# A change to a kernel

A Trainium2 kernel in Tile. Each change is traced through the code before it is run; then its result is given, and at the end why.

## The inputs

From the reference program:

~~~python
D_MODEL = 1024
BATCH = 1
SEQ = 2048
DEPTH = 1
HEAD_DIM = 64
N_Q_HEADS = 8
N_KV_HEADS = 2
GQ = N_Q_HEADS // N_KV_HEADS
WINDOW = 128
BLOCK = 128
ROPE_THETA = 10000.0
D_A = N_Q_HEADS * HEAD_DIM
D_KV = N_KV_HEADS * HEAD_DIM
CHUNK = 128
N_GROUPS = 4
D_B = D_MODEL // 2
GROUP_W = D_B // N_GROUPS
EPS = 1e-6
NEG = -1e30
SPLIT_SIZES = [D_A, D_KV, D_KV, D_A,
               D_B, D_B, D_B,
               2 * D_MODEL]
SPLIT_IDX = [int(s) for s in np.cumsum(SPLIT_SIZES)[:-1]]
D_IN = int(sum(SPLIT_SIZES))
kernel_name = "hybrid_swa_sink_gmlp_gated_block"
_drawn_inputs = setup_inputs
def setup_inputs(seed: int = 0) -> dict:
    key = jax.random.key(seed)
    ks = jax.random.split(key, 18)
    f32 = jnp.float32
    nrm = lambda k, shape, s: jax.random.normal(k, shape, f32) * s
    x = jax.random.normal(ks[0], (BATCH, SEQ, D_MODEL), f32)
    c = jax.random.normal(ks[1], (BATCH, D_MODEL), f32)
    positions = jnp.broadcast_to(jnp.arange(SEQ, dtype=jnp.int32), (BATCH, SEQ))
    return {
        "x": x,
        "c": c,
        "positions": positions,
        "w_ada": nrm(ks[2], (DEPTH, D_MODEL, 3 * D_MODEL), 0.5 * D_MODEL ** -0.5),
        "b_ada": nrm(ks[3], (DEPTH, 3 * D_MODEL), 0.02),
        "g_pre": 1.0 + nrm(ks[4], (DEPTH, D_MODEL), 0.05),
        "g_post": 1.0 + nrm(ks[5], (DEPTH, D_MODEL), 0.05),
        "w_in": nrm(ks[6], (DEPTH, D_MODEL, D_IN), D_MODEL ** -0.5),
        "sinks": nrm(ks[7], (DEPTH, N_Q_HEADS), 1.0),
        "ln_v_g": 1.0 + nrm(ks[8], (DEPTH, D_B), 0.05),
        "ln_v_b": nrm(ks[9], (DEPTH, D_B), 0.02),
        "w_s": nrm(ks[10], (DEPTH, N_GROUPS, CHUNK, CHUNK), CHUNK ** -0.5),
        "b_s": 1.0 + nrm(ks[11], (DEPTH, N_GROUPS, CHUNK), 0.1),
        "w_proj_a": nrm(ks[12], (DEPTH, D_A, D_MODEL), D_A ** -0.5),
        "w_proj_b": nrm(ks[13], (DEPTH, D_B, D_MODEL), D_B ** -0.5),
        "w_out": nrm(ks[14], (DEPTH, D_MODEL, D_MODEL), D_MODEL ** -0.5),
    }
def setup_inputs(seed=0):
    import zlib
    import numpy as np
    out = dict(_drawn_inputs(seed))
    spreads = {}
    factors = {'g_post': 3.502, 'sinks': 37.504, 'ln_v_g': 8.0, 'ln_v_b': 35.317, 'b_s': 2.746}
    for name, (base, spread) in spreads.items():
        noise = np.random.default_rng([zlib.crc32(name.encode()), seed]).standard_normal(out[name].shape)
        drawn = base * np.exp(spread * noise) if base else spread * noise
        out[name] = __import__('jax').numpy.asarray(drawn.astype(out[name].dtype))
    for name, factor in factors.items():
        out[name] = (out[name] * factor).astype(out[name].dtype)
    return out
~~~

## The kernel

This version passes the check below. Parts that the changes do not touch are left out, as marked.

~~~python
import math
from contextlib import ExitStack
import concourse.bass as bass
import concourse.tile as tile
from concourse import mybir
from concourse._compat import with_exitstack
F32 = mybir.dt.float32
F32R = mybir.dt.float32r
I32 = mybir.dt.int32
AF = mybir.ActivationFunctionType
ALU = mybir.AluOpType
AX = mybir.AxisListType
P = 128
D = 1024
KT = D // P
SEQ = 2048
NG = 4
TG = 512
NS = 2
NT = 1024
NB = SEQ // P
NEG = -1e30
EPS = 1e-6
SM = 0.125
MAGIC = 12582912.0
NPAIR = 19
LA = 3
C_C, C_BSH, C_BSC, C_GPRE, C_LNG, C_LNB, C_INV, C_SGN = 0, 8, 16, 24, 32, 36, 40, 41
NCOL = 42
def _pieces(v, bits):
    hi = round(v * 2.0**bits) / 2.0**bits
    return hi, v - hi
TWO_PI = 2.0 * math.pi
D1 = math.remainder(2.0**22, TWO_PI)
D0 = math.remainder(2.0**12, TWO_PI)
D1A, D1B = _pieces(D1, 11)
D0A, D0B = _pieces(D0, 11)
P1, P2 = _pieces(TWO_PI, 11)
BANK = ("X", "W", "Y", "X", "Y", "Z", "Y")
FRESH = (True, True, False, False, False, False, False)
NFIRST = 3
NLAST = 2
@with_exitstack
def hybrid_block(ctx: ExitStack, tc: tile.TileContext, xt, x, wada, wgate, wI, wP, wO,
                 colc, rowc, bs, sinks, ws, pos, consts, mcp, out):
    nc = tc.nc
    act, dve, pool, pe, sp = nc.scalar, nc.vector, nc.gpsimd, nc.tensor, nc.sync
    cp = ctx.enter_context(tc.tile_pool(name="cp", bufs=1))
    wp = ctx.enter_context(tc.tile_pool(name="wp", bufs=1))
    sb = ctx.enter_context(tc.tile_pool(name="sb", bufs=1))
    mp = ctx.enter_context(tc.tile_pool(name="mp", bufs=3))
    pX = ctx.enter_context(tc.tile_pool(name="pX", bufs=1, space=bass.MemoryType.PSUM))
    pb = ctx.enter_context(tc.tile_pool(name="pb", bufs=2, space=bass.MemoryType.PSUM))
    pS = ctx.enter_context(tc.tile_pool(name="pS", bufs=1, space=bass.MemoryType.PSUM))
    uid = [0]
    def nm(s):
        uid[0] += 1
        return f"{s}_{uid[0]}"
    BUFS = {"T": 7, "W": 4, "raw": 6, "S": 4, "e": 6, "m": 4, "x": 8, "q": 3, "v": 1, "P": 2}
    def t2(tag, shape, dt=F32):
        return sb.tile(shape, dt, tag=tag, name=nm(tag), bufs=BUFS[tag])
    def w_new():
        t = wp.tile([P, 2 * 512], F32R, tag="W", name=nm("W"), bufs=BUFS["W"])
        return t.rearrange("p (a b) -> p a b", a=2)
    def T_new(dt=F32R):
        return sb.tile([P, 8 * 512], dt, tag="T", name=nm("T"), bufs=BUFS["T"])
    def flat(tag, dt=F32):
        return t2(tag, [P, 512], dt)
    def const(shape, name, dt=F32):
        return cp.tile(shape, dt, tag=name, name=name)
    def small(n, tag):
        return mp.tile([P, n], F32, tag=tag, name=nm(tag))
    def bank():
        return pb.tile([P, 512], F32, tag="b", name=nm("b"))
    def dram(name, shape):
        return tc.dram_tile(shape, F32, name=name)
    sS = [[dram(f"sS{n}_{i}", [P, 512]) for i in range(4)] for n in range(NPAIR)]
    hT = [[dram(f"hT{p}_{kt}", [P, 512]) for kt in range(4)] for p in range(7)]
    oT = {p: [dram(f"oT{p}_{kt}", [P, 512]) for kt in range(4)] for p in (1, 2, 4, 6)}
    g_s = [[dram(f"g{f}_{i}", [P, TG]) for i in range(4)] for f in range(16)]
    za_s = [dram(f"za{i}", [P, 4, TG]) for i in range(4)]
    ya_s = [dram(f"ya{i}", [P, 4, TG]) for i in range(4)]
    yb_s = [dram(f"yb{i}", [P, 4, TG]) for i in range(4)]
    m_s = [dram(f"m{i}", [P, KT, TG]) for i in range(4)]
    vb_s = [dram(f"vb{i}", [P, 4, TG]) for i in range(4)]
    vn_s = [dram(f"vn{s}", [P, 8, 512]) for s in range(NS)]
# ... lines 87 to 90 left out
    rs_s = dram("rs_s", [1, NT])
    col = const([P, 48], "col")[:, 0:NCOL]
    sp.dma_start(col, colc)
    ones = const([P, P], "ones")
    dve.memset(ones, 1.0)
    wide = ones[:, None, :].broadcast_to([P, 4, P])
    nhalf = const([P, 16], "nhalf")[:, 0:8]
    dve.memset(nhalf, -0.5)
    cst = const([P, 2 * P], "cst")
    act.dma_start(cst, consts)
    ident, mC = cst[:, 0:P], cst[:, P : 2 * P]
    mcpt = const([P, P], "mcpt", I32)
    snk8 = const([P, 16], "snk8")[:, 0:8]
    AS = const([P, 2 * KT], "AS")
    A, SH = AS[:, 0:KT], AS[:, KT : 2 * KT]
    wT = const([P, 4, P], "wT")
    Tt = const([P, 4, P], "Tt")
    BK = {b: pX.tile([P, 512], F32, tag=b, name=f"bank{b}") for b in "XYZW"}
    def pow_rstd(dst, src, scale, eps=EPS):
        n = src.shape[1]
        v = small(n, "pw")
        pool.tensor_scalar(out=v, in0=src, scalar1=scale, scalar2=eps, op0=ALU.mult, op1=ALU.add)
        pool.tensor_tensor(out=dst, in0=v, in1=nhalf[:, :n], op=ALU.pow)
    def sub(o, a, b):
        dve.tensor_tensor(out=o, in0=a, in1=b, op=ALU.subtract)
    def psub(o, a, b, op=ALU.subtract):
        pool.tensor_tensor(out=o, in0=a, in1=b, op=op)
    def add(o, a, b):
        dve.tensor_tensor(out=o, in0=a, in1=b, op=ALU.add)
    def split(src, hi, lo):
        act.copy(hi, src)
        sub(lo, src, hi.bitcast(F32))
    def mm3(o, w, t, kts, start, stop):
        last = kts[-1]
        for kt in kts:
            sl = slice(kt * P, (kt + 1) * P)
            for n, (i, j) in enumerate(((0, 0), (0, 1), (1, 0))):
                pe.matmul(o, w[:, i, sl], t[:, j, kt, :], start=start and kt == kts[0] and n == 0,
                          stop=stop and kt == last and n == 2, skip_group_check=True)
    loads, preps, sums, ready = [], [], [], []
    cur = {"load": 0, "prep": 0, "sum": 0, "cap": 3}
    taken, due = [0], []
    def low_now():
        while due:
            due.pop(0)()
    def fetch_to(k):
        while cur["load"] < len(loads) and loads[cur["load"]][0] <= min(k, cur["cap"]):
            loads[cur["load"]][1]()
            cur["load"] += 1
    def want(n):
        while cur["prep"] < min(n + 1, len(preps)):
            k = cur["prep"]
            fetch_to(k + 4)
            low_now()
            ready.append(w_of(preps[k]()))
            while cur["sum"] < min(k + 2, len(sums)):
                for f in sums[cur["sum"]]:
                    f()
                cur["sum"] += 1
            fetch_to(k + 5)
            cur["prep"] += 1
    def w_get():
        n = taken[0]
        taken[0] += 1
        want(n + LA)
        if n + LA >= len(preps):
            low_now()
        w = ready[n]
        ready[n] = None
        return w
    def w_of(src):
        w = w_new()
        act.copy(w[:, 0, :], src)
        due.append(lambda: sub(w[:, 1, :], src, w[:, 0, :].bitcast(F32)))
        return w
    hooks, slot = {}, [0]
    def later(n, f, post=False):
        hooks.setdefault((slot[0] + n, post), []).append(f)
    def do_hooks(post):
        for f in hooks.pop((slot[0], post), ()):
            f()
    def step(body):
        do_hooks(False)
        body()
        do_hooks(True)
        slot[0] += 1
    def fetch(env, key, src, tag="raw"):
        def f():
            r = flat(tag) if tag != "P" else t2("P", [P, 528])[:, 0:512]
            sp.dma_start(r if len(src.shape) == 2 else r.rearrange("p (a b) -> p a b", a=src.shape[1]), src)
            env[key] = r
        return f
    def combos(env, n, first):
        def keep(i, t):
            if n is not None:
                later(1, lambda: sp.dma_start(sS[n][i], t))
        def s13():
            s1 = env["S1"] = flat("S")
            psub(s1, env["A21"], env["A22"], ALU.add)
            psub(env["A21"], env["A11"], env["A21"])
            keep(0, s1)
            keep(2, env["A21"])
        second = sub if first else psub
        def s2():
            second(env["A11"], env["S1"], env["A11"])
            keep(1, env["A11"])
        def s4():
            low_now()
            second(env["A12"], env["A12"], env["A11"])
            keep(3, env["A12"])
        sums.extend([[], [s13, s2], [], [], [s4], [], []] if first else [[s13], [], [s2], [], [s4], [], []])
        preps.extend([lambda k=k: env[k] for k in ("A11", "S1", "A11", "A12", "A21", "A12", "A22")])
    def stream_fresh(quads, n=None):
        env, at = {}, len(preps)
        first = n is not None and n < NFIRST
        plan = [(0, "A11", "raw"), (1, "A21", "raw"), (1, "A22", ("P", "P", "S")[n] if first else "raw"),
                (3, "A12", "S" if first else "raw")]
        if first:
            plan.append((6, "A22", "raw"))
        for off, key, tag in plan:
            loads.append((at + off, fetch(env, key, quads[key], tag)))
        combos(env, n, first)
    def stream_stored(quads, n):
        env, at = {}, len(preps)
        srcs = (quads["A11"], sS[n][0], sS[n][1], quads["A12"], sS[n][2], sS[n][3], quads["A22"])
        for off, src in enumerate(srcs):
            loads.append((at + off, fetch(env, off, src)))
            preps.append(lambda off=off: env[off])
            sums.append([])
    def wI_quads(n):
        return {k: wI[n, i] for i, k in enumerate(("A11", "A12", "A21", "A22"))}
    def m_quads(s, i):
        a, b = m_s[2 * s], m_s[2 * s + 1]
        ts = slice(i * P, (i + 1) * P)
        return {"A11": a[:, 0:4, ts], "A12": a[:, 4:8, ts], "A21": b[:, 0:4, ts], "A22": b[:, 4:8, ts]}
    def by_product(m):
        lo = len(preps) - 7 * m
        for z in (preps, sums):
            z[lo:] = [z[lo + 7 * i + p] for p in range(7) for i in range(m)]
        mine = [(lo + ((k - lo) % 7) * m + (k - lo) // 7, f) for k, f in loads if k >= lo]
        loads[:] = [z for z in loads if z[0] < lo] + sorted(mine, key=lambda z: z[0])
    def presum(n):
        env, q = {}, wI_quads(n)
        for key in ("A11", "A21", "A22", "A12"):
            fetch(env, key, q[key], "x")()
        def s13():
            env["S1"] = flat("S")
            psub(env["S1"], env["A21"], env["A22"], ALU.add)
            psub(env["A21"], env["A11"], env["A21"])
            store(2, sS[n][0], env["S1"])
            store(2, sS[n][2], env["A21"])
        def s2():
            psub(env["A11"], env["S1"], env["A11"])
            store(2, sS[n][1], env["A11"])
        def s4():
            psub(env["A12"], env["A12"], env["A11"])
            store(2, sS[n][3], env["A12"])
        later(3, s13)
        later(5, s2)
        later(6, s4)
    for n in range(NPAIR - NLAST):
        stream_fresh(wI_quads(n), n)
        if n == NFIRST - 1:
            by_product(NFIRST)
    for n in range(NPAIR - NLAST, NPAIR):
        stream_stored(wI_quads(n), n)
# ... lines 257 to 270 left out
    def t_new():
        return T_new().rearrange("p (a b c) -> p a b c", a=2, b=4)
    def t_load(T, p, n, srcs):
        rs = []
        for src in srcs:
            rs.append(flat("x"))
            sp.dma_start(rs[-1], src)
        def high(k0):
            if k0 == 0:
                T[p] = t_new()
            for kt in (k0, k0 + 1):
                act.copy(T[p][:, 0, kt, :], rs[kt])
        def low(k0):
            for kt in (k0, k0 + 1):
                sub(T[p][:, 1, kt, :], rs[kt], T[p][:, 0, kt, :].bitcast(F32))
        for i in range(2):
            later(n, lambda i=i: high(2 * i), i == 1)
            later(n + 1, lambda i=i: low(2 * i), i == 1)
    class Block:
        def __init__(self, banks, evac, tag="e"):
            self.b, self.evac, self.tag = banks, evac, tag
        def run(self, p, w, T):
            b = self.b
            mm3(b[BANK[p]], w, T[p], range(2), FRESH[p], False)
            do_hooks("mid")
            mm3(b[BANK[p]], w, T[p], range(2, 4), False, True)
            if p == 0:
                if b["W"] is not b["Y"]:
                    self.copy("Y", "X")
            elif p == 1:
                self.wsb = flat(self.tag)
                act.copy(self.wsb, b["W"])
                if b["W"] is b["Y"]:
                    self.copy("Y", "X")
            elif p == 2:
                if b["Z"] is not b["X"]:
                    self.copy("Z", "Y")
            elif p == 3:
                self.evac("11", b["X"], True)
                if b["Z"] is b["X"]:
                    self.copy("Z", "Y")
            elif p == 4:
                c = flat("e")
                add(c, b["Y"], self.wsb)
                self.evac("22", c, False)
            elif p == 5:
                add(self.wsb, b["Z"], self.wsb)
                self.evac("12", self.wsb, False)
            else:
                self.evac("21", b["Y"], True)
        def copy(self, to, of):
            act.copy(self.b[to], self.b[of])
    def two_banks(x, y):
        return {"X": x, "Z": x, "Y": y, "W": y}
    ET = mybir.EngineType
    ctx.enter_context(tc.manual_schedule(engines={ET.PE, ET.Pool, ET.Activation, ET.DVE, ET.SP}))
    th = small(KT, "ss")
    cact = const([P, 16], "cact")[:, 0:KT]
    act.activation(out=th, in_=col[:, C_C : C_C + KT], func=AF.Tanh, scale=0.5)
    dve.scalar_tensor_tensor(out=cact, in0=th, scalar=1.0, in1=col[:, C_C : C_C + KT], op0=ALU.add, op1=ALU.mult)
    dve.tensor_scalar(out=cact, in0=cact, scalar1=0.5, scalar2=None, op0=ALU.mult)
    def warm(n):
        for _ in range(n):
            pe.matmul(BK["X"], ones, wide, start=True, stop=True, skip_group_check=True)
    adaw = [[T_new(F32).rearrange("p (a b) -> p a b", a=4) for _ in range(2)] for _ in range(2)]
    ropew = T_new(F32).rearrange("p (a b) -> p a b", a=8)
    rg = const([P, D], "rg")
    xh = [[None, None] for _ in range(KT)]
    for kt in range(4):
        xh[kt][1] = flat("q") if kt < 3 else ropew[:, 6, :]
        xh[kt][0] = (rg[:, 0:512], rg[:, 512:1024], wT.rearrange("p a b -> p (a b)"), Tt.rearrange("p a b -> p (a b)"))[kt]
    for kt in range(4):
        xh[4 + kt][1] = flat("x")
    for kt in range(4):
        xh[4 + kt][0] = flat("x")
    def x_load(h):
        for kt in range(KT):
            sp.dma_start(xh[kt][h], xt[0, kt][:, h * 512 : (h + 1) * 512])
    def ada_load(hf):
        for kk in range(KT):
            sp.dma_start(adaw[hf][kk // 4][:, kk % 4, :], wada[hf, kk])
    posi = ropew[:, 7, :].bitcast(I32)
    for g in range(NG):
        pool.dma_start(posi[32 * g : 32 * (g + 1), :], pos[g : g + 1, :].broadcast_to([32, TG]))
    x_load(0)
    ada_load(0)
    fetch_to(2)
    x_load(1)
    def rope_steps():
        a, n1, r, n0, s = (ropew[:, i, :] for i in range(5))
        def tsc(o, i, s1, op0, s2=None, op1=None):
            if op1 is None:
                dve.tensor_scalar(out=o, in0=i, scalar1=s1, scalar2=None, op0=op0)
            else:
                dve.tensor_scalar(out=o, in0=i, scalar1=s1, scalar2=s2, op0=op0, op1=op1)
        def stt(o, i, sc, i1):
            dve.scalar_tensor_tensor(out=o, in0=i, scalar=sc, in1=i1, op0=ALU.mult, op1=ALU.add)
        dve.tensor_copy(a, posi)
        yield
        tsc(a, a, col[:, C_INV : C_INV + 1], ALU.mult)
        yield
        tsc(n1, a, 2.0**-22, ALU.mult, MAGIC, ALU.add)
# ... lines 373 to 410 left out
        yield
        act.activation(out=s, in_=r, func=AF.Sin)
        sp.dma_start(cs_s[1], s)
        tsc(a, r, -1.0, ALU.mult)
# ... lines 415 to 418 left out
        yield
        act.activation(out=a, in_=a, func=AF.Sin)
        sp.dma_start(cs_s[0], a)
    rope_it = rope_steps()
    def rope_do(n):
        for _ in range(n):
            next(rope_it, None)
    sq, rbs, rs0 = [None, None], [None, None], [None, None]
    def squares(h, kts):
        for kt in kts:
            if kt == 0:
                sq[h] = flat("e")
                act.activation(out=sq[h], in_=xh[kt][h], func=AF.Square)
            else:
                t = flat("m")
                act.activation(out=t, in_=xh[kt][h], func=AF.Square)
                add(sq[h], sq[h], t)
    def rstd(h, b):
        for i in range(4):
            pe.matmul(b[:, 2 * i : 2 * i + 2], sq[h][:, i * P : (i + 1) * P], ones[:, 0:2],
                      start=True, stop=True, skip_group_check=True)
        ss = small(4, "ss")
        dve.tensor_copy(ss, b[:, 0:8].rearrange("p (t two) -> p t two", two=2)[:, :, 0])
        rs0[h] = small(4, "rs")
        pow_rstd(rs0[h], ss, 1.0 / D)
    def rstd_out(h, b):
        for i in range(4):
            pe.matmul(b[:, i * P : (i + 1) * P], rs0[h][:, i : i + 1].broadcast_to([P, P]), ident,
                      start=True, stop=True, skip_group_check=True)
        rbs[h] = flat("e")
        act.copy(rbs[h], b)
    def xn(kt, h):
        dve.tensor_tensor(out=xh[kt][h], in0=xh[kt][h], in1=rbs[h], op=ALU.mult)
    rows = {}
    def ada_row(hf, kks):
        if hf not in rows:
            rows[hf] = [bank(), bank()]
        for kk in kks:
            for i in range(2):
                pe.matmul(rows[hf][i][0:64, :], cact[:, kk : kk + 1].broadcast_to([P, 64]),
                          adaw[hf][kk // 4][:, kk % 4, i * 512 : (i + 1) * 512],
                          start=kk == 0, stop=kk == KT - 1, skip_group_check=True)
    def ada_rows_out(hf):
        rows[hf, "sb"] = rs = [flat("e"), flat("e")]
        for i in range(2):
            act.copy(rs[i][0:64, :], rows[hf][i][0:64, :])
    def ada_fin(hf):
        rs = rows[hf, "sb"]
        o = bank()
        for i in range(2):
            for kt in range(4):
                c = (i * 4 + kt) * 2
                pe.matmul(o[:, c : c + 2], rs[i][0:64, kt * P : (kt + 1) * P], ident[0:64, 0:2],
                          start=True, stop=True, skip_group_check=True)
        o2 = o[:, 0:16].rearrange("p (n two) -> p n two", two=2)[:, :, 0]
        c4 = slice(4 * hf, 4 * hf + 4)
        def tt(dst, a, b, op):
            dve.tensor_tensor(out=dst, in0=a, in1=b, op=op)
        tt(SH[:, c4], o2[:, 0:4], col[:, C_BSH + 4 * hf : C_BSH + 4 * hf + 4], ALU.add)
        tt(A[:, c4], o2[:, 4:8], col[:, C_BSC + 4 * hf : C_BSC + 4 * hf + 4], ALU.add)
        dve.scalar_tensor_tensor(out=A[:, c4], in0=A[:, c4], scalar=1.0, in1=col[:, C_GPRE + 4 * hf : C_GPRE + 4 * hf + 4],
                                 op0=ALU.add, op1=ALU.mult)
    def h_raw(kt, h):
        c1 = slice(kt, kt + 1)
        act.activation(out=xh[kt][h], in_=xh[kt][h], func=AF.Identity, scale=A[:, c1], bias=SH[:, c1])
    T = [None] * 7
    def t_src(p, kt):
        return (xh[kt][0], xh[kt][0], xh[kt][0], xh[kt + 4][0], xh[kt][1], xh[kt + 4][1], xh[kt + 4][0])[p]
    def t_y(p, kt):
        if p < 4:
            h_raw(kt + 4 * (p > 1), (0, 1, 1, 0)[p])
    def t_d(p, kt):
        if p in (1, 2, 4, 6):
            a = (None, xh[kt][1], xh[kt + 4][1], None, xh[kt + 4][1], None, xh[kt + 4][0])[p]
            b = xh[kt][1] if p == 4 else xh[kt][0]
            sub(t_src(p, kt), a, b)
    def t_hi(p, kt):
        if kt == 0 and T[p] is None:
            T[p] = t_new()
        act.copy(T[p][:, 0, kt, :], t_src(p, kt))
    def t_lo(p, kt):
        sub(T[p][:, 1, kt, :], t_src(p, kt), T[p][:, 0, kt, :].bitcast(F32))
    def t_part(p, i):
        if i < 4:
            t_y(p, i)
        if 1 <= i < 5:
            t_d(p, i - 1)
            t_hi(p, i - 1)
        if i >= 2:
            t_lo(p, i - 2)
    T[0], T[1] = t_new(), t_new()
    rope_do(10)
    squares(0, range(KT))
    warm(8)
    ada_row(0, range(0, 1))
    rstd(0, BK["Z"])
    rope_do(6)
    ada_row(0, range(1, 4))
    rstd_out(0, BK["W"])
    ada_row(0, range(4, 8))
    for kt in range(KT):
        xn(kt, 0)
    want(NFIRST - 1)
    low_now()
    ada_load(1)
    cur["cap"] = 1 << 30
    sp.dma_start(mcpt, mcp)
    sp.dma_start(snk8, sinks.broadcast_to([P, 8]))
    ada_rows_out(0)
    squares(1, range(2))
    warm(2)
    ada_fin(0)
    for i in range(6):
        t_part(0, i)
    squares(1, range(2, KT))
    ropet = {}
    def load_rope(s):
        for h in range(2):
            g = 2 * s + h
            for i, key in enumerate("cs"):
                t = flat("m")
                for r in range(4):
                    at = 64 * (r // 2) + r % 2
                    sp.dma_start(t[at : at + 64 : 2, :] if at < 64 else t[at:P:2, :], cs_s[i][32 * g : 32 * (g + 1), :])
                if key == "s":
                    later(3, lambda t=t: act.activation(out=t, in_=t, func=AF.Copy, scale=col[:, C_SGN : C_SGN + 1]))
                ropet[key, h] = t
    def setup_sgu():
        sp.dma_start(wT, ws)
        sp.dma_start(Tt.rearrange("p g t -> p (g t)"), bs.broadcast_to([P, 512]))
        def mask():
            pool.affine_select(out=wT, in_=wT, pattern=[[0, 4], [1, P]], compare_op=ALU.is_ge, fill=0.0,
                               base=0, channel_multiplier=-1)
        def go():
            rw = bank()
            pe.matmul(rw, ones, wT.rearrange("p g t -> p (g t)"), start=True, stop=True)
            later(1, lambda: fin(rw))
        def fin(rw):
            for g in range(4):
                dve.scalar_tensor_tensor(out=Tt[:, g, :], in0=rw[:, g * P : (g + 1) * P],
                                         scalar=col[:, C_LNB + g : C_LNB + g + 1], in1=Tt[:, g, :],
                                         op0=ALU.mult, op1=ALU.add)
        later(3, mask)
        later(5, go, True)
    def zero_heads():
        z = flat("S")
        pool.memset(z, 0.0)
        sp.dma_start(k_s[:, :, 0:P], z[:, 0 : 2 * P].rearrange("p (a b) -> p a b", a=2))
        sp.dma_start(v_s[:, 0, :], z[:, 0:P])
    def half(key):
        return int(key[1]) - 1
    def ft(key):
        return int(key[0]) - 1
    def store(n, dst, t):
        later(n, lambda: sp.dma_start(dst, t))
    def ev_vb(s, c0):
        def ev(key, src, psum):
            t = flat("e") if psum else src
            act.activation(out=t, in_=src, func=AF.Gelu)
            store(1, vb_s[2 * s + half(key)][:, c0 + ft(key), :], t)
        return ev
    def ln_step(s, i):
# ... lines 581 to 583 left out
        def turn():
            st["b"] = bank()
            for c in range(4):
                pe.transpose(st["b"][:, c * P : (c + 1) * P], t[:, c, :], ident)
        def stats():
            bst, mv, rv = small(6, "bst"), small(2, "mv"), small(1, "rv")
            dve.bn_stats(out=bst, in_=st["b"])
            dve.bn_aggr(out=mv, in_=bst)
            pow_rstd(rv, mv[:, 1:2], 1.0)
            st["mv"] = mv, rv
        def norm():
            mv, rv = st["mv"]
            vn = flat("q")
            dve.tensor_scalar(out=vn, in0=st["b"], scalar1=mv[:, 0:1], scalar2=rv, op0=ALU.subtract, op1=ALU.mult)
            store(1, vn_s[s][:, i, :], vn)
# ... lines 599 to 601 left out
    def rope_finish(h, R, put_out, wait):
        st = {}
        def turn():
            st["hi"] = flat("x", F32R)
            st["rot"] = st["hi"].bitcast(F32)
            for r in range(2):
                sp.dma_start(st["rot"][r:P:2, :], R[1 - r : P : 2, :])
        def mix():
            psub(st["rot"], st["rot"], ropet["s", h], ALU.mult)
            dve.tensor_tensor(out=R, in0=R, in1=ropet["c", h], op=ALU.mult)
        def both():
            add(R, R, st["rot"])
            act.copy(st["hi"], R)
        def low():
            sub(R, R, st["rot"])
        later(1 + wait, turn)
        later(5 + wait, mix)
# ... lines 619 to 621 left out
    def rope_in(src, psum, tag):
        if not psum:
            return src
        R = flat(tag)
        act.copy(R, src)
        return R
    def ev_kv(s):
        def ev(key, src, psum):
            h = half(key)
            if ft(key) == 0:
                def put_out(hi, lo):
                    ks = slice(P + s * NT + h * 512, P + s * NT + (h + 1) * 512)
                    for i, t in enumerate((hi, lo)):
                        sp.dma_start(k_s[:, i, ks], t)
                rope_finish(h, rope_in(src, psum, "e"), put_out, (7, 4)[h] if s == 0 else h)
            else:
                t = src
                if psum:
                    t = flat("e")
                    act.copy(t, src)
                def turn():
                    b = bank()
                    for c in range(4):
                        pe.transpose(b[:, c * P : (c + 1) * P], t[:, c * P : (c + 1) * P], ident)
                    def out_():
                        o = flat("qS"[s])
                        act.copy(o, b)
                        at = 1 + s * 8 + h * 4
                        store(1, v_s[:, at : at + 4, :], o.rearrange("p (a b) -> p a b", a=4))
                    later(1, out_)
                later(2, turn, True)
        return ev
    def ev_q(s, g0):
        def ev(key, src, psum):
            h, g = half(key), g0 + ft(key)
            def put_out(hi, lo):
                for i, t in enumerate((hi, lo)):
                    sp.dma_start(q_s[s][:, i, g, h * 512 : (h + 1) * 512], t)
            rope_finish(h, rope_in(src, psum, "x"), put_out, ("11", "22", "12", "21").index(key))
        return ev
    def silu2(src, dst, psum, then=None):
        act.activation(out=dst, in_=src, func=AF.Tanh, scale=0.5)
        def go():
            dve.scalar_tensor_tensor(out=dst, in0=dst, scalar=1.0, in1=src, op0=ALU.add, op1=ALU.mult)
            if then is not None:
                then()
        later(0 if psum else 1, go, psum)
    def ev_za(s, g0):
        def ev(key, src, psum):
            t = flat("e")
            silu2(src, t, psum)
            store(2, za_s[2 * s + half(key)][:, g0 + ft(key), :], t)
        return ev
    def ev_g(s, j):
        def ev(key, src, psum):
            t = flat("e") if psum else src
            act.activation(out=t, in_=src, func=AF.Tanh, scale=0.5)
            store(1, g_s[j + 8 * ft(key)][2 * s + half(key)], t)
        return ev
    def uz_load(s, c, st):
        for h in range(2):
            st["v", h] = t2("x", [P, 4, P])
            sp.dma_start(st["v", h], vn_s[s][:, 4 * h : 4 * h + 4, c * P : (c + 1) * P])
    def ev_uz(s, c, st):
        def sv(h):
            b = bank()
            for ch in range(4):
                pe.matmul(b[:, ch * P : (ch + 1) * P], st["v", h][:, ch, :], wT[:, c, :], start=True, stop=True)
            later(1, lambda: sv_out(h, b))
        def sv_out(h, b):
            t = flat("x")
            dve.scalar_tensor_tensor(out=t.rearrange("p (c t) -> p c t", c=4),
                                     in0=b.rearrange("p (c t) -> p c t", c=4),
                                     scalar=col[:, C_LNG + c : C_LNG + c + 1],
                                     in1=Tt[:, c, None, :].broadcast_to([P, 4, P]), op0=ALU.mult, op1=ALU.add)
            st["sv", h] = t
        for h in range(2):
            later(2 * h, lambda h=h: sv(h), True)
        def fin(h):
            t = st["sv", h]
            dve.tensor_tensor(out=t, in0=t, in1=st["u", h], op=ALU.mult)
            dve.tensor_tensor(out=t, in0=t, in1=st["z", h], op=ALU.mult)
            store(1, yb_s[2 * s + h][:, c, :], t)
# ... lines 705 to 716 left out
    def att_block(b):
# ... lines 718 to 729 left out
        def load_v():
            st["v"] = t2("v", [P, 2, P])
            sp.dma_start(st["v"], v_s[:, b : b + 2, :])
        def load_z():
            st["z"] = t2("e", [P, 4, P])
            sp.dma_start(st["z"], za_s[b // 4][:, :, (b % 4) * P : (b % 4 + 1) * P])
        def scores(kv):
            q, k = st.pop(("qk", kv))
            S = pS.tile([P, 2, 512], F32, tag="s", name=nm("s"))
            for g in range(4):
                o = S[:, g // 2, (g % 2) * 256 : (g % 2 + 1) * 256]
                pe.matmul(o, q[:, g, :], k[:, 0, :], start=True, stop=False)
                pe.matmul(o, q[:, g, :], k[:, 1, :], start=False, stop=True)
            st["S", kv] = S.rearrange("p b (k j) -> p (b k) j", k=2)
# ... lines 744 to 753 left out
        def exps(kv, gs):
            if 0 in gs:
                st["P", kv] = t2("P", [P, 528])[:, 0:516].rearrange("p (g j) -> p g j", g=4)
                st["sm", kv] = small(4, "sm")
            for g in gs:
                act.activation(out=st["P", kv][:, g, :], in_=st["S", kv][:, g, 0 : P + 1], func=AF.Exp, scale=SM,
                               bias=st["nb", kv][:, g : g + 1], accum_out=st["sm", kv][:, g : g + 1])
        def recip(kv):
            st["rc", kv] = small(4, "rc")
            dve.reciprocal(out=st["rc", kv], in_=st["sm", kv])
        def norm(kv, gs):
            for g in gs:
                act.activation(out=st["P", kv][:, g, 0:P], in_=st["P", kv][:, g, 0:P], func=AF.Copy,
                               scale=st["rc", kv][:, g : g + 1])
        def trans(kv):
            t = st["t", kv] = bank()
            for g in range(4):
                pe.transpose(t[:, g * P : (g + 1) * P], st["P", kv][:, g, 0:P], ident)
        def masks(kv):
            t = st["t", kv]
            pc, pp = flat("m"), flat("m")
            dve.tensor_tensor(out=pc.rearrange("p (m j) -> p m j", m=4), in0=t.rearrange("p (m j) -> p m j", m=4),
                              in1=mC[:, None, :].broadcast_to([P, 4, P]), op=ALU.mult)
            sub(pp, t, pc)
            st["pv", kv] = (pp, pc)
        def pv():
            o, v = bank(), st["v"]
            for k in (1, 0):
                for kv in range(2):
                    own = slice(64 * kv, 64 * (kv + 1))
                    pe.matmul(o[own, :], v[:, k, own], st["pv", kv][k], start=k == 1, stop=k == 0)
            st["o"] = o
        def gate():
            zf = st["z"].rearrange("p a b -> p (a b)")
            dve.tensor_tensor(out=zf, in0=st["o"], in1=zf, op=ALU.mult)
            store(1, ya_s[b // 4][:, :, (b % 4) * P : (b % 4 + 1) * P], st["z"])
        plan = [(9, False, load_z), (8, False, load_v)]
        for kv in range(2):
            t = 4 * kv
            plan += [(t - 3, False, lambda kv=kv: load(kv)), (t, True, lambda kv=kv: scores(kv)),
                     (t + 1, False, lambda kv=kv: top(kv)), (t + 2, False, lambda kv=kv: exps(kv, (0, 1))),
                     (t + 3, False, lambda kv=kv: exps(kv, (2, 3))), (t + 4, False, lambda kv=kv: recip(kv)),
                     (t + 4, False, lambda kv=kv: norm(kv, (0, 1))), (t + 5, False, lambda kv=kv: norm(kv, (2, 3))),
                     (t + 6, True, lambda kv=kv: trans(kv)), (t + 7, False, lambda kv=kv: masks(kv))]
        return plan + [(12, True, pv), (13, False, gate)]
    ss1 = const([P, 16], "ss1")
    def h1_stats(i):
        for h in range(2):
            t = flat("S")
            sp.dma_start(t, x[8 + i][:, h * 512 : (h + 1) * 512])
            later(3, lambda t=t, h=h: act.activation(out=t, in_=t, func=AF.Square,
                                                     accum_out=ss1[:, 2 * i + h : 2 * i + h + 1]))
    def h1_rstd():
        ss, rs = small(8, "ss"), small(8, "rs")
        s2 = ss1.rearrange("p (i two) -> p i two", two=2)
        psub(ss, s2[:, :, 0], s2[:, :, 1], ALU.add)
        pow_rstd(rs, ss, 1.0 / D)
        pool.dma_start(rs_s.rearrange("o (t p) -> p (o t)", p=P), rs)
        pool.dma_start(rg, rs_s.broadcast_to([P, NT]))
    def h1_step(kt):
        hs = []
# ... lines 815 to 818 left out
        def scaled(i):
            h = i % 2
            dve.tensor_tensor(out=hs[i], in0=hs[i], in1=rg[:, h * 512 : (h + 1) * 512], op=ALU.mult)
        def shifted(i):
            k = kt + 4 * (i // 2)
            act.activation(out=hs[i], in_=hs[i], func=AF.Identity, scale=A[:, k : k + 1], bias=SH[:, k : k + 1])
        for i in range(4):
            later(3 + i // 2, lambda i=i: scaled(i), i % 2 == 1)
            later(4 + i // 2, lambda i=i: shifted(i), i % 2 == 1)
        keep_T(hT, kt, hs, True, 6)
    def keep_T(dst, kt, hs, plain, n):
        a1, a2, b1, b2 = hs
        st = {}
        def one(key, a, b, p):
            def f():
                st[key] = flat("S")
                psub(st[key], a, st[b] if isinstance(b, str) else b)
                store(2, dst[p][kt], st[key])
            return f
# ... lines 838 to 845 left out
    def o_step(kt):
        hs = []
        for k in (kt, kt + 4):
            for h in range(2):
                hs.append(flat("x"))
                sp.dma_start(hs[-1], wO[k][:, h * 512 : (h + 1) * 512])
        keep_T(oT, kt, hs, False, 3)
    def gate_step(kk):
        for h in range(2):
            w = flat("S")
            sp.dma_start(w, wgate[kk][:, h * 512 : (h + 1) * 512])
            o = rg[:, h * 512 : (h + 1) * 512]
            def go(w=w, o=o):
                if kk == 0:
                    dve.tensor_scalar(out=o, in0=w, scalar1=cact[:, 0:1], scalar2=None, op0=ALU.mult)
                else:
                    dve.scalar_tensor_tensor(out=o, in0=w, scalar=cact[:, kk : kk + 1], in1=o, op0=ALU.mult, op1=ALU.add)
            later(3, go)
    def gate_end(h):
        sl = slice(h * 512, (h + 1) * 512)
        bg, gp = flat("S"), flat("S")
        sp.dma_start(bg, rowc[0:1, sl].broadcast_to([P, 512]))
        sp.dma_start(gp, rowc[1:2, sl].broadcast_to([P, 512]))
        o = rg[:, sl]
        def go():
            b = bank()
            pe.matmul(b, ones, o, start=True, stop=True)
            later(1, lambda: fin(b))
        def fin(b):
            dve.tensor_tensor(out=o, in0=b, in1=bg, op=ALU.add)
            dve.tensor_tensor(out=o, in0=o, in1=gp, op=ALU.mult)
        later(2, go, True)
    def yab(s, p):
        src = (ya_s, yb_s)[p // 2][2 * s + p % 2]
        return [src[:, kt, :] for kt in range(4)]
    def o_src(p):
        if p in (1, 2, 4, 6):
            return oT[p]
        k, f = {0: (0, 0), 3: (4, 0), 5: (4, 1)}[p]
        return [wO[k + kt][:, f * 512 : (f + 1) * 512] for kt in range(4)]
    gts = {}
    def g_load(s, j):
        for h in range(2):
            ga, gb = flat("m"), flat("e")
            sp.dma_start(ga, g_s[j][2 * s + h])
            sp.dma_start(gb, g_s[8 + j][2 * s + h])
            gts[s, j, h] = (ga, gb)
    def gated(t, b):
        dve.scalar_tensor_tensor(out=t, in0=t, scalar=1.0, in1=b, op0=ALU.add, op1=ALU.mult)
    def merge(s, j, h):
        ga, gb = gts.pop((s, j, h))
        add(ga, ga, gb)
        store(1, m_s[2 * s + h][:, j, :], ga)
    def run_all():
        nonlocal T
        for s in range(NS):
# ... lines 902 to 912 left out
            for c in range(4):
                later(52 + 7 * c, lambda c=c: uz_load(s, c, uz[c]))
            for i in range(8):
                for off, post, f in att_block(s * 8 + i):
                    later(62 + 8 * i + off, f, post)
            if s == 0:
                for i in range(8):
                    later(30 + 5 * i, lambda i=i: h1_stats(i))
                later(71, h1_rstd)
                for kt in range(4):
                    later(76 + 10 * kt, lambda kt=kt: h1_step(kt))
                for i in range(NLAST):
                    later(91 + 10 * i, lambda i=i: presum(NPAIR - NLAST + i))
            else:
                for kk in range(KT):
                    later(30 + 7 * kk, lambda kk=kk: gate_step(kk))
                for h in range(2):
                    later(87 + 4 * h, lambda h=h: gate_end(h))
                for kt in range(4):
                    later(86 + 8 * kt, lambda kt=kt: o_step(kt))
            n0 = 0
            if s == 0:
                n0 = NFIRST
                S = pS.tile([P, 2, 512], F32, tag="s", name=nm("s"))
                bks = [two_banks(BK["X"], BK["W"]), two_banks(BK["Y"], BK["Z"]), two_banks(S[:, 0, :], S[:, 1, :])]
                blks = [Block(bks[i], kinds[i](), "mme"[i]) for i in range(NFIRST)]
                def second_half():
                    rstd(1, BK["Z"])
                    ada_row(1, range(3))
                    rstd_out(1, BK["W"])
                    for kt in range(4):
                        xn(kt, 1)
                    for i in range(6):
                        t_part(1, i)
                    ada_row(1, range(3, 8))
                    ada_rows_out(1)
                later(2, second_half, True)
                later(3, lambda: ada_fin(1), "mid")
                for kt in range(4):
                    later(3, lambda kt=kt: xn(4 + kt, 1), True)
                later(4, lambda: dve.tensor_scalar(out=snk8, in0=snk8, scalar1=1.0 / SM, scalar2=None, op0=ALU.mult))
                for i in range(6):
                    later(4, lambda i=i: t_part(2, i), i > 2)
                for p in range(3, 7):
                    for i, (n, post) in enumerate(((-3, True), (-3, True), (-2, False), (-2, True), (-1, False), (-1, True))):
                        later(3 * p + n, lambda p=p, i=i: t_part(p, i), post)
                for n in range(5, 15):
                    later(n, lambda n=n: rope_do(1 if n < 14 else 3))
                for p in range(7):
                    for i in range(NFIRST):
                        w = w_get()
                        step(lambda: blks[i].run(p, w, T))
            for n in range(n0, NPAIR - NLAST):
                blk = Block(BK, kinds[n]())
                for p in range(7):
                    w = w_get()
                    step(lambda: blk.run(p, w, T))
            bks = [two_banks(BK["X"], BK["W"]), two_banks(BK["Y"], BK["Z"])]
            blks = [Block(bks[i], kinds[NPAIR - NLAST + i]()) for i in range(NLAST)]
            nT = [None] * 7
            for p in range(7):
                if s == 0:
                    t_load(nT, p, 2, hT[p])
                elif p < 4:
                    t_load(nT, p, 2, yab(0, p))
                for i in range(NLAST):
                    w = w_get()
                    step(lambda: blks[i].run(p, w, T))
            T = nT
        for s in range(NS):
            Y4, nT = T, [None] * 7
            g_load(s, 0)
            for j in range(KT):
                if j % 2 == 0:
                    bk = [BK["X"], BK["Y"], BK["Z"], BK["W"]]
                else:
                    S = pS.tile([P, 2, 512], F32, tag="s", name=nm("s"))
                    bk = [S[:, 0, :], bank(), S[:, 1, :], bank()]
                for p in range(4):
                    if p % 2 == 0:
# ... lines 993 to 1004 left out
                    def body():
                        mm3(bk[p], w, Y4[p], range(4), True, True)
# ... lines 1007 to 1010 left out
            T = nT
        for s in range(NS):
            for i in range(4):
                blk = Block(BK, ev_out(s, i))
                for p in range(7):
                    w = w_get()
                    step(lambda: blk.run(p, w, T))
        for _ in range(6):
            do_hooks(False)
            do_hooks(True)
            slot[0] += 1
        assert not hooks, sorted(hooks)
    def ev_out(s, i):
# ... lines 1024 to 1027 left out
            def get(r=r, row=row):
                for f in range(2):
                    st[r][0].append(flat("x"))
                    sp.dma_start(st[r][0][f], x[row][:, f * 512 : (f + 1) * 512])
            later(1 + r, get)
        def ev(key, src, psum):
            r, f = ft(key), half(key)
            xr, ss, ys = st[r]
            junk = flat("m")
            act.activation(out=junk, in_=src, func=AF.Square, accum_out=ss[:, f : f + 1])
            y = ys[f] = flat("e") if psum else src
            dve.tensor_tensor(out=y, in0=src, in1=rg[:, f * 512 : (f + 1) * 512], op=ALU.mult)
            if len(ys) == 2:
                later(1, lambda: scale_of(r))
        def scale_of(r):
            xr, ss, ys = st[r]
            e0, v, ry = small(1, "e0"), small(1, "pw"), small(1, "ry")
            pool.tensor_scalar(out=e0, in0=ss[:, 0:1], scalar1=1.0 / D, scalar2=16.0 * EPS, op0=ALU.mult, op1=ALU.add)
            pool.tensor_scalar(out=v, in0=ss[:, 1:2], scalar1=1.0 / D, scalar2=e0, op0=ALU.mult, op1=ALU.add)
            pool.tensor_tensor(out=ry, in0=v, in1=nhalf[:, 0:1], op=ALU.pow)
            later(1, lambda: finish(r, ry))
        def finish(r, ry):
            xr, ss, ys = st[r]
            row = s * 8 + r * 4 + i
            for f in range(2):
                dve.scalar_tensor_tensor(out=xr[f], in0=ys[f], scalar=ry, in1=xr[f], op0=ALU.mult, op1=ALU.add)
                store(1, out[row * P : (row + 1) * P, f * 512 : (f + 1) * 512], xr[f])
        return ev
    run_all()
def _layout(inputs):
    import numpy as np
    a = {k: np.asarray(v) for k, v in inputs.items()}
    f = np.ascontiguousarray
    x = a["x"][0]
    r = {}
    r["xt"] = f(x.reshape(NS, NT, KT, P).transpose(0, 2, 3, 1))
    r["x"] = f(x.reshape(NB, P, D))
    wada = a["w_ada"][0].reshape(KT, P, 3, KT, P)
    r["wada"] = f(wada[:, :, :2].reshape(KT, P, 2, 2, 512).transpose(3, 0, 1, 2, 4)).reshape(2, KT, P, 1024)
    r["wgate"] = f(wada[:, :, 2]).reshape(KT, P, D)
    w = a["w_in"][0]
    o = np.cumsum([0, 512, 128, 128, 512, 512, 512, 512, 2048])
    wq, wk, wv, wza, wu, wvb, wzb, wg = (w[:, o[i] : o[i + 1]] for i in range(8))
    heads = np.arange(512).reshape(2, 4, 64).transpose(1, 0, 2).reshape(-1)
    wq, wk = (z.reshape(D, -1, 2, 32).transpose(0, 1, 3, 2).reshape(D, -1) for z in (wq, wk))
    wq, wza = wq[:, heads], wza[:, heads]
    def gates(j):
        return [wg[:, j * P : (j + 1) * P], wg[:, D + j * P : D + (j + 1) * P]]
    cols = [wvb, wk, wv, wq[:, 0:256]] + gates(0) + [wq[:, 256:512], wza]
    for c in range(4):
        cols += [wu[:, c * P : (c + 1) * P], wzb[:, c * P : (c + 1) * P]]
    for j in range(1, KT):
        cols += gates(j)
    q = np.concatenate(cols, axis=1).reshape(2, 4, P, NPAIR, 2, P)
    r["wI"] = f(q.transpose(3, 4, 0, 2, 1, 5)).reshape(NPAIR, 4, P, 512)
    pa = a["w_proj_a"][0][heads].reshape(4, P, KT, P)
    pb = a["w_proj_b"][0].reshape(4, P, KT, P)
    r["wP"] = f(np.stack([pa, pb]).transpose(3, 0, 2, 1, 4)).reshape(KT, 2, P, 512)
    r["wO"] = f(a["w_out"][0].reshape(KT, P, D))
    col = np.zeros((P, NCOL), np.float32)
    ba = a["b_ada"][0].reshape(3, KT, P)
    col[:, C_C : C_C + 8] = a["c"][0].reshape(KT, P).T
    col[:, C_BSH : C_BSH + 8] = ba[0].T
    col[:, C_BSC : C_BSC + 8] = ba[1].T
    col[:, C_GPRE : C_GPRE + 8] = a["g_pre"][0].reshape(KT, P).T
    col[:, C_LNG : C_LNG + 4] = a["ln_v_g"][0].reshape(4, P).T
    col[:, C_LNB : C_LNB + 4] = a["ln_v_b"][0].reshape(4, P).T
    inv = np.float32(10000.0) ** (-np.arange(32, dtype=np.float32) / np.float32(32))
    col[:, C_INV] = np.tile(inv, 4)
    col[:, C_SGN] = np.tile(np.float32([-1.0, 1.0]), 64)
    r["colc"] = col
    r["rowc"] = f(np.stack([a["b_ada"][0][2048:], a["g_post"][0]]))
    r["bs"] = f(a["b_s"][0].reshape(1, 512))
    r["sinks"] = f(a["sinks"][0].reshape(1, 8))
    r["ws"] = f(a["w_s"][0].transpose(2, 0, 1))
    r["pos"] = f(a["positions"].reshape(NG, TG))
    i = np.arange(P)
    le = (i[:, None] <= i[None, :]).astype(np.float32)
    r["consts"] = f(np.concatenate([np.eye(P, dtype=np.float32), le], axis=1))
    r["mcp"] = (i[None, :] <= i[:, None]).astype(np.int32)
    return r
_ORDER = ["xt", "x", "wada", "wgate", "wI", "wP", "wO", "colc", "rowc", "bs", "sinks", "ws", "pos", "consts", "mcp"]
def kernel(**inputs):
    import numpy as _np
    import concourse.bacc as _bacc
    import concourse.tile as _tile
    from concourse import mybir as _mybir
    from concourse.bass_utils import run_bass_kernel_spmd as _run
    data = _layout(inputs)
    nc = _bacc.Bacc("TRN2", target_bir_lowering=False, num_devices=1)
    arrays, args = {}, []
    for name in _ORDER:
        a = data[name]
        arrays[f"in_{name}"] = a
        args.append(nc.dram_tensor(f"in_{name}", a.shape, _mybir.dt.from_np(a.dtype), kind="ExternalInput").ap())
    args.append(nc.dram_tensor("out_0", (SEQ, D), _mybir.dt.float32, kind="ExternalOutput").ap())
    with _tile.TileContext(nc) as tc:
        hybrid_block(tc, *args)
    r = _run(nc, [arrays], core_ids=[0])
    return r.results[0]["out_0"].reshape(1, SEQ, D)
~~~

## The check

Each version is built for the chip and then run in the instruction-level simulator with its race detector on. The run must end, and the outputs must be finite and agree with the reference within bounds. A version can fail by a data race, a semaphore race, a deadlock, NaN or inf, wrong values, a read of memory that it has not written, or a refusal by the build. The simulator fills memory that was never written with NaN and refuses most reads of bytes that still belong to an earlier tile. Tile gives a tile its slot at its first write; tiles of one tag take their slots in the order in which the code first writes them, while other ready work may be reordered; a deadlock over slots is found when the kernel is built.

## Change 1, to the kernel above

~~~diff
--- before.py
+++ after.py
@@ -56,7 +56,7 @@
     def nm(s):
         uid[0] += 1
         return f"{s}_{uid[0]}"
-    BUFS = {"T": 7, "W": 4, "raw": 6, "S": 4, "e": 6, "m": 4, "x": 8, "q": 3, "v": 1, "P": 2}
+    BUFS = {"T": 7, "W": 4, "raw": 8, "S": 4, "e": 6, "m": 4, "x": 10, "q": 5, "v": 1, "P": 2}
     def t2(tag, shape, dt=F32):
         return sb.tile(shape, dt, tag=tag, name=nm(tag), bufs=BUFS[tag])
     def w_new():
@@ -184,13 +184,16 @@
         def keep(i, t):
             if n is not None:
                 later(1, lambda: sp.dma_start(sS[n][i], t))
+        second = sub if first else psub
         def s13():
             s1 = env["S1"] = flat("S")
-            psub(s1, env["A21"], env["A22"], ALU.add)
-            psub(env["A21"], env["A11"], env["A21"])
+            if first:
+                add(s1, env["A21"], env["A22"])
+            else:
+                psub(s1, env["A21"], env["A22"], ALU.add)
+            second(env["A21"], env["A11"], env["A21"])
             keep(0, s1)
             keep(2, env["A21"])
-        second = sub if first else psub
         def s2():
             second(env["A11"], env["S1"], env["A11"])
             keep(1, env["A11"])
@@ -455,20 +458,22 @@
             rows[hf] = [bank(), bank()]
         for kk in kks:
             for i in range(2):
-                pe.matmul(rows[hf][i][0:64, :], cact[:, kk : kk + 1].broadcast_to([P, 64]),
+                pe.matmul(rows[hf][i][64 * i : 64 * (i + 1), :], cact[:, kk : kk + 1].broadcast_to([P, 64]),
                           adaw[hf][kk // 4][:, kk % 4, i * 512 : (i + 1) * 512],
                           start=kk == 0, stop=kk == KT - 1, skip_group_check=True)
     def ada_rows_out(hf):
         rows[hf, "sb"] = rs = [flat("e"), flat("e")]
         for i in range(2):
-            act.copy(rs[i][0:64, :], rows[hf][i][0:64, :])
+            own = slice(64 * i, 64 * (i + 1))
+            act.copy(rs[i][own, :], rows[hf][i][own, :])
     def ada_fin(hf):
         rs = rows[hf, "sb"]
         o = bank()
         for i in range(2):
             for kt in range(4):
                 c = (i * 4 + kt) * 2
-                pe.matmul(o[:, c : c + 2], rs[i][0:64, kt * P : (kt + 1) * P], ident[0:64, 0:2],
+                own = slice(64 * i, 64 * (i + 1))
+                pe.matmul(o[:, c : c + 2], rs[i][own, kt * P : (kt + 1) * P], ident[own, 64 * i : 64 * i + 2],
                           start=True, stop=True, skip_group_check=True)
         o2 = o[:, 0:16].rearrange("p (n two) -> p n two", two=2)[:, :, 0]
         c4 = slice(4 * hf, 4 * hf + 4)
@@ -507,30 +512,32 @@
         if i >= 2:
             t_lo(p, i - 2)
     T[0], T[1] = t_new(), t_new()
-    rope_do(10)
     squares(0, range(KT))
-    warm(8)
+    warm(10)
     ada_row(0, range(0, 1))
     rstd(0, BK["Z"])
     rope_do(6)
-    ada_row(0, range(1, 4))
+    ada_row(0, range(1, 2))
     rstd_out(0, BK["W"])
-    ada_row(0, range(4, 8))
+    ada_row(0, range(2, 8))
     for kt in range(KT):
         xn(kt, 0)
-    want(NFIRST - 1)
+    want(0)
     low_now()
+    rope_do(5)
+    squares(1, range(2))
     ada_load(1)
     cur["cap"] = 1 << 30
     sp.dma_start(mcpt, mcp)
     sp.dma_start(snk8, sinks.broadcast_to([P, 8]))
     ada_rows_out(0)
-    squares(1, range(2))
     warm(2)
     ada_fin(0)
+    squares(1, range(2, 4))
     for i in range(6):
         t_part(0, i)
-    squares(1, range(2, KT))
+    want(NFIRST - 1)
+    squares(1, range(4, KT))
     ropet = {}
     def load_rope(s):
         for h in range(2):
@@ -937,15 +944,15 @@
                 bks = [two_banks(BK["X"], BK["W"]), two_banks(BK["Y"], BK["Z"]), two_banks(S[:, 0, :], S[:, 1, :])]
                 blks = [Block(bks[i], kinds[i](), "mme"[i]) for i in range(NFIRST)]
                 def second_half():
-                    rstd(1, BK["Z"])
-                    ada_row(1, range(3))
+                    ada_row(1, range(2))
                     rstd_out(1, BK["W"])
                     for kt in range(4):
                         xn(kt, 1)
                     for i in range(6):
                         t_part(1, i)
-                    ada_row(1, range(3, 8))
+                    ada_row(1, range(2, 8))
                     ada_rows_out(1)
+                later(2, lambda: rstd(1, BK["Z"]), "mid")
                 later(2, second_half, True)
                 later(3, lambda: ada_fin(1), "mid")
                 for kt in range(4):
@@ -1114,7 +1121,7 @@
     from concourse import mybir as _mybir
     from concourse.bass_utils import run_bass_kernel_spmd as _run
     data = _layout(inputs)
-    nc = _bacc.Bacc("TRN2", target_bir_lowering=False, num_devices=1)
+    nc = _bacc.Bacc("TRN2", target_bir_lowering=False, num_devices=1, dynamic_dma_scratch_size=4096)
     arrays, args = {}, []
     for name in _ORDER:
         a = data[name]
~~~

### Trace

1. Hunks, in order.
- `BUFS`: "raw" 6→8, "x" 8→10, "q" 3→5, in pool `sb`.
- `combos.s13`: for `first`, the sum and difference move from GpSimd to DVE; tiles "S", "raw", "P".
- `ada_row`: i=1 writes PSUM partitions 64:128 of `rows[hf][1]`, tag "b".
- `ada_rows_out`: copies `own` partitions into "e" tiles.
- `ada_fin`: operands at partitions `own`, `ident[own, 64*i:64*i+2]`, output bank `o`.
- Prologue reorder: `rope_do`, `squares(1, …)`, `want(0)` early, `want(2)` late; tags "e", "m", "W", "raw", "P", "S", "T".
- `second_half`: `rstd(1, BK["Z"])` becomes a "mid" hook of slot 2.
- `dynamic_dma_scratch_size=4096`.

2. Does SBUF fit? Bytes per partition. Each `flat` tile is 2048.
- T: 7×16384 = 114688. W: 4×4096 = 16384.
- Old 2 KiB tags: 6+4+6+4+8+3 = 31 slots = 63488. New: 8+4+6+4+10+5 = 37 slots = 75776.
- v 1024; P 2×2112 = 4224.
- `cp`: col 192, ones 512, nhalf 64, cst 1024, mcpt 512, snk8 64, AS 64, wT 2048, Tt 2048, cact 64, rg 4096, ss1 64 = 10752.
- `mp`: printed tags pw, ss, rs, bst, mv, rv, sm, rc, e0, ry, plus "nb" and perhaps more in `top`, which is left out. With three slots of 32 bytes each, about 1100 to 1300; with 64-byte slots, about twice that.

Old total: about 211,700 of about 212,800; the Trainium skill, "SBUF — State Buffer", gives 224 KiB active less a 16 KiB descriptor scratch. New total: about 224,000 of about 225,100. Growth is 12288 and the scratch shrinks by 12288, so the margin stays near 1.1 KiB, provided the argument sets that carveout.

3. Does the smaller scratch hold the GpSimd descriptors? The printed Pool DMAs are four `posi` loads of 32 rows each, `pool.dma_start(rs_s.rearrange("o (t p) -> p (o t)", p=P), rs)` and the `rg` broadcast. The `rs_s` store has a strided last dim, so 128×8 = 1024 single-element descriptors per side, 64 per engine, 16 bytes each: 1 KiB per engine ring against 4096 bytes. The Trainium skill does not say how the builder bounds this. The count fits by that arithmetic, and a residual risk remains.

4. `s13` on DVE. Inputs are full `[128,512]` fp32 SBUF tiles starting at partition 0, so both inputs share a quadrant. `second` is defined before `s13` runs. The order stays `add(s1, A21, A22)`, `A21 = A11 − A21`, then `s2` overwrites A11. After `by_product(3)`, `sums[3..5]` hold `[s13, s2]` for n=0,1,2. `want` step k runs sums below k+2, so n=0 fires at k=2. `low_now()` at the start of k=2 has already issued the low halves of `w_of` for k=0 and k=1, which read A11 before `s2` overwrites it. For n=1, fired at k=3, the low half of k=2 is issued first. Values are unchanged.

5. `ada_row` for i=1: lhsT `[128,64]`, rhs `[128,512]`, output partitions 64:128, a legal column position. `rows[hf][0]` and `[1]` are separate `bank()` tiles, each with `start` at kk=0 and `stop` at kk=7. For hf=0 kk runs 0 | 1 | 2..7; for hf=1, 0..1 | 2..7. All eight terms land. `act.copy(rs[1][64:128], rows[hf][1][64:128])` reads exactly the written partitions.

6. `ada_fin` values. For i=1, `ident[64:128, 64:66]` has a one at (64,64) and (65,65), so column 0 selects `rs[1][64, …]`. All 64 rows are equal because `cact` is broadcast. lhsT and rhs both start at partition 64. Columns c = 0,2,4,6 for i=0 and 8,10,12,14 for i=1; `o2` reads the even ones. The arithmetic holds.

7. `ada_fin` bank. Do two row tiles now write one bank? The i=0 matmuls have K=64 on SBUF partitions 0:64, row tile 0. The i=1 matmuls have K=64 on partitions 64:128, row tile 64. Both write `o[:, c:c+2]`, all 128 partitions of the single `o = bank()`. The matmul at c=6 (row tile 0) is followed directly by c=8 (row tile 64). In the passing code all eight ran on row tile 0. The Trainium skill, "PSUM — Partial Sum Buffer", states that different row tiles may not access one bank at the same time, that software must synchronise them, and that such writes raise a collision or give silently wrong sums at 1–2 columns. The Trainium skill, "TensorE: Matmul & The Clock Gate", states that matmuls on different row groups start a few ns apart and run together, so queue order does not separate them. Tile gives two TensorE instructions queue order only.

Does any wait close it? The c=8 matmul waits on the ACT copy into `rs[1]`. That copy is issued before `warm(2)` and depends on nothing in the i=0 matmuls, so it orders c=8 after ACT, not after c=6. The columns are disjoint, but it is because Tile gives two TensorE instructions queue order only that no wait joins them. No printed line separates the two row tiles in bank `o`, in `ada_fin(0)` or `ada_fin(1)`.

8. Slots in the new prologue. Tag "e" (6): `sq[0]`, `rbs[0]`, `sq[1]`, `rs[0]`, `rs[1]` make five, as before in another order. Tag "m" is transient. `want(0)`: `fetch_to(4)` is capped at 3; `fetch_to(2)` earlier loaded three A11; index 3 loads A21 ("raw") and A22 ("P"). With the cap lifted, `want(2)` fetches up to index 7: "raw" holds 3 A11 + 3 A21 = 6 of 8. Index 5 takes A22 on "S", and `s13` takes a second "S". W tiles: 3 of 4.

Tag "T" (7): four `adaw`, `ropew`, T[0], T[1]. Their first writes follow code order: `ada_load(1)` precedes `t_part(0, ·)`, and T[1] is written in `second_half`. No cycle forms here.

9. Rope steps. Old prologue 10+6 = 16; new 6+5 = 11. The hooks give 9+3 = 12, so totals are 28 and 23. Part of `rope_steps` and the call of `load_rope` are left out, so whether 23 steps reach both `cs_s` stores cannot be settled from the printed lines.

10. `rstd(1, BK["Z"])` at slot 2 "mid". Slot 2 is p=0, block 2, on `S[:,0]`. `BK["Z"]` is block 1's Y/W bank. At p=0, `b["W"] is b["Y"]`, so no copy goes there; block 1 first writes it at slot 4, p=1, with `FRESH[1]` true. `sq[1]` is complete after `squares(1, range(4, KT))`. `Block.run` calls `do_hooks("mid")` between the two `mm3` calls, and the open group sits in another bank, so its bits are untouched. `rs0[1]` is set before `rstd_out(1, …)` in the post hook. `BK["W"]` is reused by block 0 at slot 3 with `start`.

11. Weighing. Space is tight but balanced to the byte. The `s13`, `rstd` and slot changes close. The rope count is open on unseen lines, and its effect would appear only when `load_rope` reads `cs_s`, later than `ada_fin(0)`. The scratch size is a possible build refusal with no printed evidence. The one fault shown by printed lines is step 7: unordered TensorE writes from row tiles 0 and 64 into bank `o`, present on every schedule and met in the prologue. The version is expected to stop there with a PSUM bank conflict, unless the builder adds a wait or the detector does not model row tiles.

Verdict before the run: it fails with a data race (chance of passing: 30 in 100).

### Result

The version failed with a data race.

~~~text
PsumBankConflict: PSUM bank conflict (core 0): PE WRITE(b_44_482) and the earlier PE WRITE(b_44_482) both use PSUM bank 4, partitions 0-31, and nothing orders them: the earlier instruction is PE instruction #40 and engine PE is only synchronized with PE instructions through #34. PSUM collision: two Tensor Engine matmuls from different row tiles (stationary operands at SBUF partitions 0 and 64, tiling mode 64x128) write the same PSUM bank quadrant (partitions 0-127 and 0-127) without ordering. The PE array runs different row tiles of one tiling mode concurrently; on trn2 this is NRT error 1004 (PSUM_COLLISION) at 4 or more fp32 columns per matmul and silently wrong sums at 1-2 columns.
Prior Instruction I-486 :  PE Matmult out=[dt.float32@b_44_482_set+6:[[512, 128], [1, 2]]] in=[dt.float32@cst_297_set:[[256, 64], [1, 2]], dt.float32@e_42_476_set+384:[[512, 64], [1, 128]]] start_tensor_calc=True stop_tensor_calc=True tile_size=(64, 128) tile_position=(0, 0) 
Current Instruction I-487 :  PE Matmult wait:S[Activation_49]>=15 out=[dt.float32@b_44_482_set+8:[[512, 128], [1, 2]]] in=[dt.float32@cst_297_set+16448:[[256, 64], [1, 2]], dt.float32@e_43_477_set+32768:[[512, 64], [1, 128]]] start_tensor_calc=True stop_tensor_calc=True tile_size=(64, 128) tile_position=(64, 0) 
~~~

## Trying a fix

Step 7 found it. Prior I-486 is the i=0, kt=3 matmul at `b_44_482` +6, operands at partition 0; current I-487 is i=1, kt=0 at +8, operands at 64. Its wait on Activation_49 does not order it after I-486. The row tiles need separate banks; `pv` and `ada_row` keep K=128.

~~~diff
--- before.py
+++ after.py
@@ -469,17 +469,17 @@
     def ada_fin(hf):
         rs = rows[hf, "sb"]
-        o = bank()
+        o = [bank(), bank()]
         for i in range(2):
             for kt in range(4):
                 c = (i * 4 + kt) * 2
                 own = slice(64 * i, 64 * (i + 1))
-                pe.matmul(o[:, c : c + 2], rs[i][own, kt * P : (kt + 1) * P], ident[own, 64 * i : 64 * i + 2],
+                pe.matmul(o[i][:, c : c + 2], rs[i][own, kt * P : (kt + 1) * P], ident[own, 64 * i : 64 * i + 2],
                           start=True, stop=True, skip_group_check=True)
-        o2 = o[:, 0:16].rearrange("p (n two) -> p n two", two=2)[:, :, 0]
+        o2 = [b[:, 0:16].rearrange("p (n two) -> p n two", two=2)[:, :, 0] for b in o]
         c4 = slice(4 * hf, 4 * hf + 4)
         def tt(dst, a, b, op):
             dve.tensor_tensor(out=dst, in0=a, in1=b, op=op)
-        tt(SH[:, c4], o2[:, 0:4], col[:, C_BSH + 4 * hf : C_BSH + 4 * hf + 4], ALU.add)
-        tt(A[:, c4], o2[:, 4:8], col[:, C_BSC + 4 * hf : C_BSC + 4 * hf + 4], ALU.add)
+        tt(SH[:, c4], o2[0][:, 0:4], col[:, C_BSH + 4 * hf : C_BSH + 4 * hf + 4], ALU.add)
+        tt(A[:, c4], o2[1][:, 4:8], col[:, C_BSC + 4 * hf : C_BSC + 4 * hf + 4], ALU.add)
         dve.scalar_tensor_tensor(out=A[:, c4], in0=A[:, c4], scalar=1.0, in1=col[:, C_GPRE + 4 * hf : C_GPRE + 4 * hf + 4],
                                  op0=ALU.add, op1=ALU.mult)
~~~

Each row tile writes its own live bank, so I-486 and I-487 no longer meet. Both "b" slots are free once `ada_rows_out` has copied the two row banks, and the two DVE reads that follow release them before the next `bank()` user; PSUM stays at eight banks. Columns and values are unchanged. The remaining risk is older: the rope calls fell from 28 to 23, and unseen steps may leave `cs_s[0]` unwritten. Chance of passing: 66 in 100.

The patched version produced NaN or inf.

~~~text
NonfiniteError: cs0_288 has 16384 nan elements, 100%
~~~

### A second try, on top of the first

The bank conflict is gone; the fault that it hid now shows, the one left open in step 9. The message says that all 16384 elements read from `cs0_288` are NaN. That is 32 × 512, the size of one `load_rope` read of `cs_s[i]`, so the name is likely `cs_s[0]`, whose declaration is left out. `rope_steps` stores `cs_s[0]` after its last yield. Before the change `next` ran 10+6 times in the prologue and 9+3 times in the hooks, 28 in all; the change replaced `rope_do(10)` by `rope_do(5)`, leaving 23. The generator therefore likely stops short of its last store. A repair must supply the five lost steps by slot 14. The hooks of slots 5 to 9 can take them, which leaves the lighter prologue as the change made it.

~~~diff
--- before.py
+++ after.py
@@ -965,5 +965,5 @@
                         later(3 * p + n, lambda p=p, i=i: t_part(p, i), post)
                 for n in range(5, 15):
-                    later(n, lambda n=n: rope_do(1 if n < 14 else 3))
+                    later(n, lambda n=n: rope_do(2 if n < 10 else 1 if n < 14 else 3))
                 for p in range(7):
                     for i in range(NFIRST):
~~~

The hooks now run 5×2 + 4×1 + 3 = 17 steps, and with 11 in the prologue that is 28 again. By the end of slot 9 both versions stand at 21 steps, so the last stores fall in the slots where the passing kernel has them, and `ropew` is finished before T[6] begins at slot 15. Slices 0 to 4 hold no x data. Remaining risks are the left-out lines and the smaller descriptor scratch. Chance of passing: 86 in 100.

The patched version passed the check.

The run confirms both repairs together: separate banks end the conflict, and the restored steps end the NaN. The patched version, not run on a chip, cures both faults. It gives up the free "b" slot during `ada_fin`. "must supply the five lost steps by slot 14" is too strong: five restores the old total, but with lines of `rope_steps` left out, fewer might do, and neither the number nor the slot was tested alone. The printed lines also do not show whether 23 calls never reach the `cs_s[0]` store or only emit it after the load in the code; the added steps would mend either.

## Why change 1 failed

Two faults are decided by two rules. The PSUM page cited in step 7 and the first message both say that different row tiles of one tiling mode must not write one bank × quadrant unordered. In the passing kernel all eight matmuls used `rs[i][0:64, …]`, one row tile, where program order sufficed.

The second is a rule of the check: a float DRAM tile that no store has written reads as NaN. Python generators add to it that code behind a `yield` is emitted only when a later `next` reaches it. The passing kernel was protected by its 28 calls, since `next(rope_it, None)` lets surplus calls do nothing; too few calls are equally silent when the kernel is built, and a store that they do not reach before the load is emitted does not serve that load.

A chip would be harmed by both. At 2 columns per matmul the page and the message give silently wrong sums, here feeding `SH` and `A`. The rope load would bring in whatever the DRAM tile held.

The trace in hindsight. Step 7 decided the first failure: it named the pair c=6 and c=8, the two row tiles, and the ACT wait that does not order them. The run got past the build, which settles that SBUF fits. Step 2 had estimated the tags in the left-out `top` and assumed what `dynamic_dma_scratch_size` sets. Step 3 rested on a guess about descriptor rings; the patched version passed with the smaller scratch, the `rs_s` store included. Step 9 counted 28 and 23 rightly and named the place where the loss would appear. Step 11 ranked it below the bank conflict as the later of the two, and the second run bore that out. The verdict named only the first fault, although the open count alone was enough to fail the version.

To carry over. When a change moves the operands of matmuls with K of 64 or less to another start partition, list the row tile, the PSUM bank and the output quadrants of each matmul. Matmuls from different row tiles of one tiling mode must not write one bank × quadrant without a wait or an explicit drain between them, even when their columns are disjoint; separate banks avoid it. When a change moves the calls that advance a generator, add up the calls before and after, in total and up to each use of what it stores: a shortfall can drop or delay its last instructions without an error at build.
